# A change to a kernel

A Trainium2 kernel in raw Bass. Each change is traced through the code before it is run; then its result is given, and at the end why.

## The inputs

From the reference program:

~~~python
D_MODEL = 1024
BATCH = 1
SEQ = 256
DEPTH = 2
CHUNK = 64
HEAD_DIM = 64
N_MIXERS = 4
HEADS_PER_GROUP = 4
GROUP_W = HEADS_PER_GROUP * HEAD_DIM
D_MIX = N_MIXERS * GROUP_W
Q_BLOCK = 128
SWA_KV_HEADS = 2
SWA_WINDOW_CHUNKS = 2
KV_W_SWA = SWA_KV_HEADS * HEAD_DIM
CHUNK_LEFT = 8
REL_CLIP = 128
ALIBI_MAX_BIAS = 8.0
D_FF_DENSE = 2816
N_EXPERTS = 8
TOP_K = 2
D_FF_EXPERT = 3584
RMS_EPS = 1e-6
COL_SIZES = (GROUP_W, GROUP_W, GROUP_W,
             GROUP_W, KV_W_SWA, KV_W_SWA,
             GROUP_W, GROUP_W, GROUP_W,
             GROUP_W, GROUP_W, GROUP_W, HEADS_PER_GROUP)
IN_COLS = sum(COL_SIZES)
kernel_name = "hybrid_chunk_causal_parallel_heads_moe"
_drawn_inputs = setup_inputs
def setup_inputs(seed: int = 0) -> dict:
    key = jax.random.key(seed)
    ks = jax.random.split(key, 20)
    n_dense = (DEPTH + 1) // 2
    n_moe = DEPTH // 2
    nrm = jax.random.normal
    f32 = jnp.float32
    return {
        "x": nrm(ks[0], (BATCH, SEQ, D_MODEL), f32),
        "g_mix": 1.0 + 0.02 * nrm(ks[1], (DEPTH, D_MODEL), f32),
        "w_in": nrm(ks[2], (DEPTH, D_MODEL, IN_COLS), f32) * D_MODEL ** -0.5,
        "b_f": jnp.linspace(2.0, 6.0, HEADS_PER_GROUP, dtype=f32)[None, :] + 0.1 * nrm(ks[3], (DEPTH, HEADS_PER_GROUP), f32),
        "g_q": 1.0 + 0.02 * nrm(ks[4], (DEPTH, 3, HEAD_DIM), f32),
        "g_k": 1.0 + 0.02 * nrm(ks[5], (DEPTH, 3, HEAD_DIM), f32),
        "swa_sinks": 0.5 * nrm(ks[6], (DEPTH, HEADS_PER_GROUP), f32),
        "rel_bias": 0.5 * nrm(ks[7], (DEPTH, HEADS_PER_GROUP, 2 * REL_CLIP + 1), f32),
        "g_out": 1.0 + 0.02 * nrm(ks[8], (DEPTH, N_MIXERS, GROUP_W), f32),
        "w_out": nrm(ks[9], (DEPTH, D_MIX, D_MODEL), f32) * D_MIX ** -0.5,
        "g_ffn": 1.0 + 0.02 * nrm(ks[10], (DEPTH, D_MODEL), f32),
        "w_ff_gate": nrm(ks[11], (n_dense, D_MODEL, D_FF_DENSE), f32) * D_MODEL ** -0.5,
        "w_ff_up": nrm(ks[12], (n_dense, D_MODEL, D_FF_DENSE), f32) * D_MODEL ** -0.5,
        "w_ff_down": nrm(ks[13], (n_dense, D_FF_DENSE, D_MODEL), f32) * D_FF_DENSE ** -0.5,
        "w_router": nrm(ks[14], (n_moe, D_MODEL, N_EXPERTS), f32) * D_MODEL ** -0.5,
        "w_exp_gate": nrm(ks[15], (n_moe, N_EXPERTS, D_MODEL, D_FF_EXPERT), f32) * D_MODEL ** -0.5,
        "w_exp_up": nrm(ks[16], (n_moe, N_EXPERTS, D_MODEL, D_FF_EXPERT), f32) * D_MODEL ** -0.5,
        "w_exp_down": nrm(ks[17], (n_moe, N_EXPERTS, D_FF_EXPERT, D_MODEL), f32) * D_FF_EXPERT ** -0.5,
    }
def setup_inputs(seed=0):
    import zlib
    import numpy as np
    out = dict(_drawn_inputs(seed))
    spreads = {}
    factors = {'g_q': 2.763, 'swa_sinks': 4.963}
    for name, (base, spread) in spreads.items():
        noise = np.random.default_rng([zlib.crc32(name.encode()), seed]).standard_normal(out[name].shape)
        drawn = base * np.exp(spread * noise) if base else spread * noise
        out[name] = __import__('jax').numpy.asarray(drawn.astype(out[name].dtype))
    for name, factor in factors.items():
        out[name] = (out[name] * factor).astype(out[name].dtype)
    return out
~~~

## The kernel

This version passes the check below. Parts that the changes do not touch are left out, as marked.

~~~python
from contextlib import ExitStack
import numpy as np
import concourse.bass as bass
from concourse import mybir
ALU = mybir.AluOpType
ACT = mybir.ActivationFunctionType
AX = mybir.AxisListType
F32 = mybir.dt.float32
F32R = mybir.dt.float32r
I32 = mybir.dt.int32
ds = bass.ds
P = 128
T = 256
NT = T // P
D = 1024
KD = D // P
L = 2
H = 4
# ... lines 19 to 25 left out
E = 8
# ... lines 27 to 29 left out
SC = 3 * P
# ... lines 31 to 35 left out
YB = (6, 4)
UNIT = 4096
LINE = 128
# ... lines 39 to 50 left out
SETS = [[(8, 2, 3), (0, 1, 6)], [(4, 5, 0), (2, 3, 6)]]
HIGH = [(4, 5, 7), (1, 8, 7)]
UNITS = {g: [(0, 512, 0), (0, 512, 1)] + ([] if g == "B" else [(512, COLS[g] - 512, 0), (512, COLS[g] - 512, 1)])
         for g in ORDER}
FT = 512
# ... lines 56 to 77 left out
C_ID, C_UP, C_NEGLOW = 0, 128, 128 + 257
C_AMASK = C_NEGLOW + 256
C_ANEG, C_CAUSAL, C_BLOCK = C_AMASK + SC, C_AMASK + 2 * SC, C_AMASK + 3 * SC
C_ALIBI = C_AMASK + 4 * SC
C_IOTA = C_ALIBI + H * SC
C_REV = C_IOTA + P
C_TOK = C_REV + E
C_ALL = C_TOK + NT
C_FEW = C_UP
C_ROUTE = C_FEW + KD * P
# ... lines 88 to 118 stand in the diff
SOFT = [g for g in ORDER if g != "A"]
FIRST_OUT = [("D", 0), ("A", 0)]
# ... lines 121 to 127 stand in the diff
    c[:, C_ID:C_ID + P] = p == np.arange(P)[None]
    c[:, C_UP:C_UP + 257] = p <= np.arange(257)[None] - 1
    c[:, C_NEGLOW:C_NEGLOW + 256] = -(p >= np.arange(256)[None] - P).astype(np.float32)
    col = np.arange(SC)[None]
    s, t = np.where(col < 256, p, p + P), np.where(col < 256, col, col - P)
    c[:, C_AMASK:C_AMASK + SC] = s < t
    c[:, C_ANEG:C_ANEG + SC] = np.where(s < t, 0.0, NEG)
# ... lines 135 to 145 left out
def trunk(nc, x_in, g_mix, w_in, b_f, g_q, g_k, swa_sinks, rel_bias, g_out, w_out, g_ffn,
          w_ff_gate, w_ff_up, w_ff_down, w_router, w_exp_gate, w_exp_up, w_exp_down, consts, out):
    with ExitStack() as ctx:
        def sb(name, shape, dt=F32):
            return ctx.enter_context(nc.sbuf_tensor(name, shape, dt))
# ... lines 151 to 179 left out
        con, con_r = sb_both("con", [P, C_ALL])
# ... lines 181 to 212 left out
        rinv = sb("rinv", [P, NT * H])
        esink = sb("esink", [P, NT * H])
# ... lines 215 to 222 stand in the diff
        dm = sb("dm", [P, NT])
        em = sb("em", [P, NT])
        em1 = sb("em1", [P, NT])
# ... lines 226 to 233 stand in the diff
        def scratch(l, n, size=H * SC):
            at = WIN[l]["D"] + n * H * SC
            return wmem[:, at:at + size]
        assert 4 * H * SC <= KD * COLS["D"]
        Lbufs, L2s, pTs, tabCs = [[scratch(l, n).rearrange("p (h c) -> p h c", h=H) for l in range(L)] for n in range(4)]
        spbs = [scratch(l, 2, NT * H * P).rearrange("p (n c) -> p n c", c=P) for l in range(L)]
        hankels = [wmem[:, HANKEL[l]:HANKEL[l] + H * T].rearrange("p (h c) -> p h c", h=H) for l in range(L)]
# ... lines 241 to 252 left out
        xeh_r = [slots(qf_r, 0), slots(hf_r, 0)]
        xel_r = [slots(qf_r, 1), slots(hf_r, 1)]
# ... lines 255 to 257 left out
        order = [ps[:, 0, 4 * E:5 * E], ps[:, 0, 8 * E:9 * E]]
        total = ps[:, 0, 9 * E:10 * E]
        back = con[:, C_BACK:C_BACK + T]
        rows = con[:, C_ROWS:C_ROWS + D]
        ye = con[:, C_YE:C_YE + D]
        few_r = con_r[:, C_FEW:C_FEW + KD * P].rearrange("p (k t) -> p k t", t=P)
        def table(at, *shape):
            n = 1
            for size in shape:
# ... lines 267 to 277 stand in the diff
        hid = [sq[:], obuf[:].rearrange("p a b -> p (a b)")]
        def few_hidden(a, bufs, low):
            return a[:, bufs, :].rearrange("p (b a t) -> p b a t", a=2, t=FEW)[:, :, low, :]
# ... lines 281 to 299 left out
        hi_ready = [sem(f"high_{kind}_ready") for kind in ("gate", "up", "down")]
# ... lines 301 to 357 left out
        r_dve = sem("router_dve_step")
# ... lines 359 to 362 left out
        gx_full = sem("gather_done")
        gx_dve = sem("gather_low_ready")
        gx_act = sem("gather_high_ready")
# ... lines 366 to 371 left out
        idx_full = sem("row_numbers_summed")
# ... lines 373 to 376 left out
        ye_dve = sem("expert_out_read_dve")
        ye_act = sem("expert_out_read_act")
        placing = sem("experts_placing_step")
        placed_ready = sem("experts_placed")
        fold_act = sem("few_upper_half_moved")
        fold_dve = sem("few_halves_added")
# ... lines 383 to 387 left out
            eng.wait_ge(tr_free[n % 2], l * (NFILL // 2) + n // 2 + 1)
# ... lines 389 to 395 stand in the diff
        EXPERT_STEPS = FE // FT
        assert FD == (DENSE_STEPS - 1) * FT + FT // 2 and DENSE_STEPS % 2 == 0 and EXPERT_STEPS % 2 == 1
        MOE_STEPS = E * EXPERT_STEPS
        def steps(eng, one, n, first, use):
            if n == DENSE_STEPS:
                for s in range(n):
                    one(s, s % 2, first + s, use + s // 2)
# ... lines 403 to 428 left out
        def scale_qk(eng, l, gi, g, t):
# ... lines 430 to 436 left out
            for b0, b1, s in ((0, 2, sq_), (2, nb, sk_)):
                dst = qkT[:, gi % 2, b0:b1, t * P:(t + 1) * P]
                src = bank((g, "qk", t))[:, b0 * P:b1 * P].rearrange("p (b c) -> p b c", c=P)
                if t == 0:
                    ins = eng.tensor_scalar(dst, src, s, None, ALU.mult)
                else:
                    ins = eng.activation(dst, src, ACT.Copy, scale=s)
            ins.then_inc(tr_free[FILL[g, "qk", t] % 2], 1)
# ... lines 445 to 566 left out
        def _(pe):
# ... lines 568 to 831 left out
            def gate_up(l, i, step, bufs, src, t, cols, count, kinds=(0, 1)):
                for kind in kinds:
# ... lines 834 to 836 left out
                    for k in range(KD):
                        if t == 0 and k % 2 == 0:
                            pe.wait_ge(lo_ready[kind], step * QUARTERS + (k // 2 + 1))
                        xhk, xlk = src[0][:, k, t * P:(t + 1) * P], src[1][:, k, t * P:(t + 1) * P]
# ... lines 841 to 865 left out
            def all_tokens(l, n, first_step, use):
                src = (xh_r, hT_r)
                def one(s, i, step, use_):
# ... lines 869 to 900 left out
            pe.transpose(ps[:, 0, 0:G_FFN], grow[0:G_FFN, :], con[0:G_FFN, C_ID:C_ID + G_FFN]).then_inc(gains_T, 1)
# ... lines 902 to 904 left out
            every = up[:, P + 1:2 * P + 1]
# ... lines 906 to 916 left out
            pe.wait_ge(r_dve, R_MASK[0])
            pe.matmul(order[0], up[:, 1:P + 1], mask[:, 0, :], start=True, stop=True)
            pe.matmul(ps[:, 0, 8 * E:10 * E].rearrange("p (a e) -> p a e", e=E), every,
                      mask[:, 0:1, :].broadcast_to([P, 2, E]), start=True, stop=False, skip_group_check=True).then_inc(r_pe, 1)
# ... lines 921 to 926 left out
            pe.wait_ge(r_dve, R_MASK[1])
            pe.matmul(order[1], up[:, 1:P + 1], mask[:, 1, :], start=False, stop=True, skip_group_check=True)
            pe.matmul(total, every, mask[:, 1, :], start=False, stop=True, skip_group_check=True).then_inc(r_pe, 1)
# ... lines 930 to 932 left out
            def index(n, m):
                pe.wait_ge(sel_ready, n)
                for t in range(NT):
                    mm = pe.matmul(index_bank(m), sel[:, t, :], con[:, C_TOK + t:C_TOK + t + 1],
                                   start=(t == 0), stop=(t == NT - 1))
# ... lines 938 to 944 stand in the diff
                        mm = pe.transpose(ps[:, 2 * ((m + 1 + half) % 2) + 1, b * P:b * P + slots_],
                                          rows[0:slots_, k * P:(k + 1) * P], ident[0:slots_, 0:slots_])
                    mm.then_inc(gx_full, 1)
            def back_transposes():
                pe.wait_ge(ye_dve, E - 1)
# ... lines 950 to 952 left out
            def half_up(m, kind):
# ... lines 954 to 958 left out
                if kind == 1:
                    for n in range(1, E):
                        if m == INDEX_AT[n] + 1:
                            pe.wait_ge(idx_ready, n)
                        if m == ROWS_AT[n] + 1:
                            pe.wait_ge(gx_dve, n * KD + KD // 2)
                        if m == ROWS_AT[n] + 2:
                            pe.wait_ge(gx_dve, n * KD + KD)
                for k in range(KD):
                    if kind == 0 and m == 0:
# ... lines 969 to 980 stand in the diff
                mm.then_inc((g_full, u_full)[kind], 2)
            def few_transposes(m):
                pe.wait_ge(h_ready, (DENSE_STEPS + m) * 2 + 2)
                for b in range(FT // P):
                    mm = pe.transpose(ps[:, 2 * (m % 2), b * FEW:(b + 1) * FEW], hid[m % 2][0:FEW, b * P:(b + 1) * P],
# ... lines 986 to 992 stand in the diff
                    pe.wait_ge(lo_ready[2], step * QUARTERS + b + 1)
                    both = hh_r[:, i, b * P:(b + 1) * P]
                    for half in range(2):
                        o, c = ps[:, YB[1] + half, :], slice(half * 512, (half + 1) * 512)
# ... lines 997 to 1021 left out
                                  start=True, stop=True).then_inc(e_full, 1)
# ... lines 1023 to 1040 stand in the diff
            def slots_path():
                for m in range(MOE_STEPS):
                    half_up(m, 0)
                    for n in range(1, E):
                        if m == INDEX_AT[n]:
                            index(n, m)
# ... lines 1047 to 1054 left out
                        slot_down(m - 1)
                        slot_transposes(m)
# ... lines 1057 to 1063 stand in the diff
            def tokens_path():
                pe.wait_ge(all_low, 1)
                pe.wait_ge(gx_dve, KD)
                pe.wait_ge(x_added, 4)
                all_tokens(1, MOE_STEPS, DENSE_STEPS, DENSE_STEPS // 2)
            pe.wait_ge(r_dve, R_COUNT)
            by_most(pe, slots_path, tokens_path)
        @block.scalar
        def _(act):
            def norm_read(l, name, i):
# ... lines 1074 to 1077 left out
                for b in range(4):
                    k = 4 * (i % 2) + b
                    c = (G_FFN if y else G_MIX) + l * KD + k
                    ins = act.activation((xh_r if parts else hT)[:, k, t * P:(t + 1) * P],
                                         bank((name, i))[:, b * P:(b + 1) * P], ACT.Copy, scale=gT[:, c:c + 1])
                ins.then_inc(xh_ready if parts else tr_free[1], 1)
# ... lines 1084 to 1135 left out
            def softmax(l, g, h):
                if h == 0:
                    act.wait_ge(m_ready, 3 * l + SOFT.index(g) + 1)
                for t in range(NT):
                    c0, c1 = (0, P) if t == 0 else (P, SC)
                    n = t * H + h
                    ins = act.activation(Lbufs[l][:, h, c0:c1], Lbufs[l][:, h, c0:c1], ACT.Exp, bias=nm[:, n:n + 1],
# ... lines 1143 to 1163 left out
            def read_oT(l, g):
                filled(act, l, (g, "oT"))
                for kk in range(2):
                    k = 2 * CAT[g] + kk
                    c = G_OUT + l * 8 + k
                    ins = act.activation(oT[:, :, k * P:(k + 1) * P],
# ... lines 1170 to 1270 left out
            def all_tokens(l, n, first_step, use):
                def one(s, i, step, use_):
# ... lines 1273 to 1277 left out
                    after = FT if s is None else hidden_cols(s + 1, l == 0)
# ... lines 1279 to 1288 left out
            act.wait_ge(r_dve, R_DIFF)
            act.activation(em[:], dm[:], ACT.Exp).then_inc(r_act, 1)
            def gather_high(n, half, bank_):
                q = GATHERED[n]
                act.wait_ge(gx_full, n * 2 + half + 1)
# ... lines 1294 to 1300 stand in the diff
                act.activation(back, ps[:, 4, 0:T], ACT.Copy).then_inc(gx_back, 1)
            def read_out(q):
                if q == LAST:
                    act.wait_ge(out_full, 2)
                else:
# ... lines 1306 to 1312 stand in the diff
                ins.then_inc(ye_act, 1)
            def fold(m, kind):
                i = m % 2
                act.wait_ge((g_full, u_full)[kind], (DENSE_STEPS + m) * 2 + 2)
# ... lines 1317 to 1323 stand in the diff
                act.activation(few_hidden(hh_r, m % 2, 0), ps[:, 2 * (m % 2), 0:4 * FEW].rearrange("p (b t) -> p b t", t=FEW),
                               ACT.Copy).then_inc(hh_ready, 2)
            def slots_path():
# ... lines 1327 to 1339 stand in the diff
                        high(1, 1 - i, 1, step + 1, (step + 1) // 2)
                    if m in READ_AT:
# ... lines 1342 to 1348 stand in the diff
                    fetched = [n for n in range(1, E) if m == ROWS_AT[n]]
                    for n in fetched:
                        gather_high(n, 0, 2 * (1 - i) + 1)
                    if m + 1 < MOE_STEPS:
# ... lines 1353 to 1359 stand in the diff
                act.wait_ge(gx_dve, KD)
                act.activation(xh_r, hT[:], ACT.Copy).then_inc(all_high, 1)
                act.activation(lg2[:, 0, 0:NT], dm[:], ACT.Copy).then_inc(ye_act, E - 1)
                all_tokens(1, MOE_STEPS, DENSE_STEPS, DENSE_STEPS // 2)
            gather_high(0, 0, 4)
            gather_high(0, 1, 5)
            act.wait_ge(r_dve, R_COUNT)
            by_most(act, slots_path, tokens_path)
        @block.gpsimd
        def _(pool):
# ... lines 1370 to 1373 left out
            def rstd(mean, total, scale, out_, part, ready, value):
                pool.tensor_scalar(mean, total, scale, EPS, ALU.mult, ALU.add).then_inc(part, 1)
# ... lines 1376 to 1403 left out
            def relative_table(l):
# ... lines 1405 to 1409 left out
                for h in range(H):
                    for c0, c1 in ((0, P), (P, SC)):
# ... lines 1412 to 1414 left out
                        ins = pool.tensor_tensor(tabCs[l][:, h, c0:c1], backward,
                                                 con[:, C_BLOCK + c0:C_BLOCK + c1], ALU.add)
                ins.then_inc(s_tabm, 1)
# ... lines 1418 to 1439 left out
            def place_experts():
                rev = con[:, C_REV:C_REV + E]
                count = [0]
                def done(ins):
                    count[0] += 1
# ... lines 1445 to 1468 stand in the diff
                if n > 1:
# ... lines 1470 to 1472 left out
            def keep(q):
                pool.wait_ge(ye_dve, q + 1)
                pool.wait_ge(ye_act, q + 1)
# ... lines 1476 to 1493 left out
        def _(dve):
            def router_rows(t):
                dve.wait_ge(rx_ready, NT * (2 * L - 1) + t + 1)
                dve.tensor_scalar(xs[:, t, :], x[:, t, :], rx[:, 2 * L - 1, t:t + 1], None, ALU.mult).then_inc(xs_ready, 1)
            def norm_read(l, name, parts):
                c0 = (G_FFN if name == "y" else G_MIX) + l * KD
                if name == "y" and l == 0:
                    for i in parts:
                        t = i // 2
                        dve.wait_ge(xh_ready, i + 1)
                        for b in range(4):
                            k = 4 * (i % 2) + b
                            ins = dve.scalar_tensor_tensor(
# ... lines 1507 to 1509 left out
                        ins.then_inc(tr_free[i % 2], 1)
                    return
                for i in parts:
                    t = i // 2
                    filled(dve, l, (name, i))
                    dve.tensor_tensor(hT[:, 0:4, t * P:(t + 1) * P], bank((name, i)).rearrange("p (b c) -> p b c", c=P),
                                      spread(gT[:, c0:c0 + 4], 4, P), ALU.mult).then_inc(tr_free[0], 1)
            def spread(ap, n, width):
                return ap.unsqueeze(2).broadcast_to([P, n, width])
            def other_gains():
# ... lines 1520 to 1522 left out
                dve.tensor_scalar(gT[:, G_Q:G_K], gT[:, G_Q:G_K], SCALE, None, ALU.mult).then_inc(gains, 1)
                dve.wait_ge(gains, 3)
            def x_low(l, t):
                dve.wait_ge(hx_high, NT * l + t + 1)
                cols = slice(t * P, (t + 1) * P)
                dve.tensor_tensor(xs_low[l][:, :, cols], hT[:, :, cols], xs_high[l][:, :, cols], ALU.subtract).then_inc(hx_low, 1)
            def w_in_low(l, g, q):
                dve.wait_ge(w_high, NQ * l + 4 * SPLIT.index(g) + q + 1)
# ... lines 1531 to 1544 left out
            def scale_unit(l, g, u):
# ... lines 1546 to 1554 left out
                if g == "B":
                    for half in range(2):
                        src = pbank(m)[:, half * P:(half + 1) * P].rearrange("p (b c) -> p b c", c=HD)
                        dst = stage[:, u, 0:2 * P].rearrange("p (b a c) -> p b a c", b=2, a=2)[:, :, half, :]
# ... lines 1559 to 1584 left out
            def table_d(l):
                dve.wait_ge(s_con, 16)
                dve.wait_ge(sc_full, l * NSU + SUSE["Dsum"] + 1)
                for c0, c1 in ((0, P), (P, SC)):
                    ins = dve.tensor_tensor(L2s[l][:, :, c0:c1], ps[:, 2:2 + H, 0:c1 - c0],
# ... lines 1590 to 1593 left out
            def softmax_logits(l, g):
# ... lines 1595 to 1597 left out
                if g == "B":
                    table = con[:, C_ALIBI:C_ALIBI + H * SC].rearrange("p (h c) -> p h c", h=H)
# ... lines 1600 to 1779 left out
            def hidden_scaled(scale, t, done, cols):
                dve.wait_ge(silu_ready, done)
                dve.wait_ge(u_full, done)
                dve.scalar_tensor_tensor(out=hid[t][:, 0:cols], in0=ps[:, 2 * t + 1, 0:cols], scalar=scale,
                                         in1=hid[t][:, 0:cols], op0=ALU.mult, op1=ALU.mult).then_inc(h_ready, 1)
            def hidden_low(bufs, done, count, cols):
                dve.wait_ge(hh_ready, done)
                dve.tensor_tensor(hl_r[:, bufs, 0:cols], ps[:, 2 * bufs, 0:cols], hh_r[:, bufs, 0:cols],
                                  ALU.subtract).then_inc(hl_ready, count)
            def all_tokens(l, n, first_step, use):
                def one(s, i, step, use_):
# ... lines 1791 to 1796 left out
                    after = FT if s is None else hidden_cols(s + 1, l == 0)
# ... lines 1798 to 1804 left out
            def select(n):
                iota = con[:, C_IOTA:C_IOTA + P]
                q = GATHERED[n]
                if n == 1:
                    dve.wait_ge(placed_ready, 1)
                for t in range(NT):
                    at, gate = slots_at[:, t, q:q + 1], gates_at[:, t, q:q + 1]
                    ins = dve.tensor_scalar(sel[:, t, :], iota, at, None, ALU.is_equal)
                    if q == LAST:
                        ins = dve.tensor_scalar(selg[:, t, :], iota, at, gate, ALU.is_equal, ALU.mult)
                ins.then_inc(sel_ready, 1)
            routed = [0]
            def done(ins):
                routed[0] += 1
                ins.then_inc(r_dve, 1)
                dve.wait_ge(r_dve, routed[0])
            def largest_two(t):
                rev, given = con[:, C_REV:C_REV + E], ps[:, t, 0:E]
# ... lines 1823 to 1842 left out
            def share_gates():
                dve.wait_ge(r_act, 1)
                done(dve.tensor_scalar(em1[:], em[:], 1.0, None, ALU.add))
                done(dve.reciprocal(p1[:], em1[:]))
                done(dve.tensor_tensor(p2[:], em[:], p1[:], ALU.mult))
                done(dve.tensor_tensor(one2, mask[:], one1, ALU.subtract))
                done(dve.tensor_tensor(gates, one1, spread(p1[:], NT, E), ALU.mult))
# ... lines 1850 to 1860 stand in the diff
                add_out(1, 1)
                number(0)
                norm_read(1, "y", (2,))
                router_rows(1)
# ... lines 1865 to 1877 stand in the diff
                assert routed[0] == R_DIFF
            dve.wait_ge(gains_T, 1)
# ... lines 1880 to 1882 left out
            all_tokens(0, DENSE_STEPS, 0, 0)
            for t in range(NT):
                dve.wait_ge(d_full, 2 * DENSE_STEPS - 1 + t)
                for half in range(2):
                    xt = x[:, t, half * 512:(half + 1) * 512]
                    dve.tensor_tensor(xt, ps[:, YB[t] + half, :], xt, ALU.add).then_inc(x_added, 1)
# ... lines 1889 to 1894 left out
            def places():
                rev = con[:, C_REV:C_REV + E].unsqueeze(1).broadcast_to([P, NT, E])
                count = [0]
                def done(ins):
                    count[0] += 1
                    ins.then_inc(pos_step, 1)
                    dve.wait_ge(pos_step, count[0])
# ... lines 1902 to 1913 left out
            def add_picked(t):
                dve.wait_ge(s_pick, 16 * 2 * (t + 1))
                for j in range(2):
                    if j:
                        dve.wait_ge(x_added, 4 + (E - 1) * (2 * t + 1))
                    dve.scalar_tensor_tensor(out=x[:, t, :], in0=xs[:, j, :], scalar=share[:, j, t:t + 1], in1=x[:, t, :],
                                             op0=ALU.mult, op1=ALU.add).then_inc(x_added, E - 1)
                dve.wait_ge(x_added, 4 + (E - 1) * (2 * t + 2))
                dve.tensor_copy(other[:, 0:1], share[:, 0, 0:1]).then_inc(pick_added, 1)
            def gather_low(n, half, bank_):
                q = GATHERED[n]
                dve.wait_ge(gx_act, n * KD + 4 * half + 4)
# ... lines 1926 to 1940 stand in the diff
                    return
                if q == LAST:
                    dve.wait_ge(out_full, 1)
                else:
                    dve.wait_ge(d_full, (DENSE_STEPS + AT[q, EXPERT_STEPS - 1] + 1) * 2)
                if q:
# ... lines 1947 to 1959 stand in the diff
                dve.wait_ge(hh_ready, (DENSE_STEPS + m) * 2 + 2)
                dve.tensor_tensor(few_hidden(hh_r, m % 2, 1), ps[:, 2 * (m % 2), 0:4 * FEW].rearrange("p (b t) -> p b t", t=FEW),
                                  few_hidden(hh_r, m % 2, 0), ALU.subtract).then_inc(hl_ready, 2)
            def add_out_slots():
                for half, banks in ((0, 4), (1, 0)):
                    for t in range(NT):
                        xt = x[:, t, half * 512:(half + 1) * 512]
                        dve.wait_ge(e_full, 2 * half + t + 1)
                        dve.tensor_tensor(xt, ps[:, banks + t, :], xt, ALU.add).then_inc(x_added, 1)
            def slots_path():
# ... lines 1970 to 1982 stand in the diff
                        hidden(i, step * 2 + 2, 2, FT)
                    for n in range(1, E):
                        if m == INDEX_AT[n]:
                            row_numbers(n, m)
                    if m + 1 < MOE_STEPS:
# ... lines 1988 to 1994 stand in the diff
                    fetched = [n for n in range(1, E) if m == ROWS_AT[n]]
                    for n in fetched:
                        gather_low(n, 0, 2 * (1 - i) + 1)
                    if m + 1 < MOE_STEPS:
# ... lines 1999 to 2001 left out
                    for n in range(1, E):
                        if m == SELECT_AT[n]:
# ... lines 2004 to 2011 stand in the diff
                dve.wait_ge(placed_ready, 1)
                m = 0
                while m < MOE_STEPS:
                    q, n = STREAM[m][0], 1
                    while m + n < MOE_STEPS and STREAM[m + n][0] == q:
                        n += 1
                    ins = dve.tensor_tensor(shares[:, :, m:m + n], gates_at[:, :, q:q + 1].broadcast_to([P, NT, n]),
                                            spread(rx[:, 2 * L - 1, :], NT, n), ALU.mult)
                    m += n
                ins.then_inc(shares_step, 1)
                dve.wait_ge(shares_step, 1)
            def tokens_path():
                dve.tensor_copy(other[:], p1[:]).then_inc(idx_ready, E - 1)
                dve.tensor_copy(r1[:], p1[:]).then_inc(ye_dve, E - 1)
# ... lines 2026 to 2028 left out
                dve.tensor_tensor(hT_r[:], hT[:], xh_r, ALU.subtract).then_inc(all_low, 1)
# ... lines 2030 to 2032 left out
                for half in range(2):
                    for t in range(NT):
                        if not half:
                            dve.wait_ge(d_full, (DENSE_STEPS + MOE_STEPS) * 2 - 1 + t)
                        xt = x[:, t, half * 512:(half + 1) * 512]
                        dve.tensor_tensor(xt, ps[:, YB[t] + half, :], xt, ALU.add).then_inc(x_added, 1)
# ... lines 2039 to 2045 left out
def kernel(**inputs):
# ... lines 2047 to 2054 left out
    for name, value in given.items():
        a = _np.ascontiguousarray(value)
        arrays[f"in_{name}_dram"] = a
        args.append(nc.dram_tensor(f"in_{name}_dram", a.shape, _mybir.dt.from_np(a.dtype), kind="ExternalInput").ap())
    for i, (shape, dtype) in enumerate(_OUTS):
        dt = _mybir.dt.from_np(_np.dtype(dtype))
        args.append(nc.dram_tensor(f"out_{i}_dram", shape, dt, kind="ExternalOutput").ap())
# ... lines 2062 to 2065 left out
~~~

## The check

Each version is built for the chip and then run in the instruction-level simulator with its race detector on. The run must end, and the outputs must be finite and agree with the reference within bounds. A version can fail by a data race, a semaphore race, a deadlock, NaN or inf, wrong values, a read of memory that it has not written, or a refusal by the build. The simulator fills memory that was never written with NaN and refuses most reads of bytes that still belong to an earlier tile. The race detector takes semaphore waits and drains, with what follows from them, as order. Queue order serves between TensorE's matmuls and transposes, except in the row-tile case below; on another engine it does not order a compute instruction's write after an earlier compute instruction's read, whatever the distance. It also counts as data races, when nothing orders them, two engines on one PSUM bank and 32-partition quadrant, reads included; two matmuls from different row tiles of one tiling mode into one bank and quadrant; and two Pool instructions in which different Q7 cores both read or both write the same 16 partitions, the cores being counted from each operand's start partition. A wait on an engine's compute instruction covers its earlier compute instructions. Most reads of SBUF or PSUM bytes last written under another tensor's name are refused, padding included.

## Change 1, to the kernel above

~~~diff
--- before.py
+++ after.py
@@ -88,31 +88,33 @@
 C_YE = C_ALIBI + H * SC - P * (KD + 2 + KD)
 C_BACK = C_YE + D
 C_ROWS = C_BACK + T
-assert C_ROUTE + 244 <= C_YE and C_ROWS + D == C_IOTA and C_FEW % LINE == 0
+assert C_ROUTE + 252 <= C_YE and C_ROWS + D == C_IOTA and C_FEW % LINE == 0
 FEW = P // 2
+KEY0 = 4.0 * (T + 1)
 LAST = E - 1
-SMALL = E - 2
+SMALL = [2, 6]
+BIG = [q for q in range(E) if q not in SMALL]
 STEPS_OF = FE // FT
-BIG = [q for q in range(E) if q != SMALL]
+NFEW = len(SMALL) * STEPS_OF
+FEW_FROM, FEW_TO = 5, 49
 def stream():
-    big = [(q, s) for q in BIG for s in range(STEPS_OF)]
-    order = []
-    for n, one in enumerate(big):
-        order.append(one)
-        if n % (E - 2) == E - 3 and n // (E - 2) < STEPS_OF:
-            order.append((SMALL, n // (E - 2)))
-    return order
+    few = [FEW_FROM + (2 * j * (FEW_TO - FEW_FROM) + NFEW - 1) // (2 * (NFEW - 1)) for j in range(NFEW)]
+    big, small = [iter([(q, s) for q in group for s in range(STEPS_OF)]) for group in (BIG, SMALL)]
+    return [next(small if m in few else big) for m in range(E * STEPS_OF)]
 STREAM = stream()
 AT = {one: m for m, one in enumerate(STREAM)}
 assert len(STREAM) == E * STEPS_OF == len(AT)
-GATHERED = [BIG[0], SMALL] + BIG[1:]
+def few_number(m):
+    q, s = STREAM[m]
+    return SMALL.index(q) * STEPS_OF + s
+GATHERED = sorted(range(E), key=lambda q: AT[q, 0])
 GATHER = {q: n for n, q in enumerate(GATHERED)}
-ROWS_AT = {n: AT[q, 0] - 2 for n, q in enumerate(GATHERED) if n}
-INDEX_AT = {n: max(m - 2, ROWS_AT.get(n - 1, 2) + 1) for n, m in ROWS_AT.items()}
-SELECT_AT = {n: max(m - 3, INDEX_AT.get(n - 1, 1)) for n, m in INDEX_AT.items()}
+ROWS_AT = {n: AT[q, 0] - (4 if q in BIG[2:] else 2) for n, q in enumerate(GATHERED) if n}
+INDEX_AT = {n: max(m - 2, ROWS_AT.get(n - 1, 1) + 1) for n, m in ROWS_AT.items()}
+SELECT_AT = {n: max(m - 3, INDEX_AT.get(n - 1, 0)) for n, m in INDEX_AT.items()}
 READ_AT = {AT[q, STEPS_OF - 1] + 1: q for q in range(E - 1)}
 assert [READ_AT[m] for m in sorted(READ_AT)] == list(range(E - 1))
-assert all(ROWS_AT[n] < INDEX_AT[n + 1] for n in range(1, E - 1)) and SELECT_AT[1] > 0
+assert all(ROWS_AT[n] < INDEX_AT[n + 1] for n in range(1, E - 1))
 G_MIX, G_FFN, G_OUT, G_Q, G_K = 0, L * KD, 2 * L * KD, 3 * L * KD, 3 * L * KD + 3 * L
 G_ALL = G_K + 3 * L
 NORMED = {(g, u): n for n, (g, u) in enumerate((g, u) for g in ORDER if g != "A" for u in range(2))}
@@ -121,7 +123,7 @@
 LAST_OUT = [("B", 1), ("C", 1)]
 EXPS = {"D": 0, "A": H, "C": H + 1, "B": 2 * H + 1}
 NEXP = 3 * H + 1
-R_MASK, R_COUNT, R_DIFF, R_ALL = (9, 19), 24, 26, 38
+R_MASK, R_COUNT, R_DIFF, R_ALL = (9, 19), 28, 30, 43
 def shape_constants():
     c = np.zeros((P, C_ALL), np.float32)
     p = np.arange(P)[:, None]
@@ -215,8 +217,8 @@
         lg2 = sb("lg2", [P, NT, E])
         tmp = sb("tmp", [P, NT, E])
         mask = sb("mask", [P, NT, E])
-        route = sb("route", [P, 4, NT, E])
-        slot, one1, one2, gates = [route[:, i, :, :] for i in range(4)]
+        route = sb("route", [P, 9, E])
+        slot, one1, one2, gates = [route[:, 2 * i:2 * i + 2, :] for i in range(4)]
         m1 = sb("m1", [P, NT])
         m2 = sb("m2", [P, NT])
         r1 = sb("r1", [P, NT])
@@ -226,8 +228,7 @@
         p1 = sb("p1", [P, NT])
         p2 = sb("p2", [P, NT])
         most = sb("most", [P, 1])
-        least = sb("least", [P, 1])
-        key = sb("key", [P, E])[:]
+        key = sb("key", [P, 2, E])
         cmax = sb("cmax", [P, 1], I32)
         expert = sb("expert", [P, E], I32)
         ps = ctx.enter_context(nc.psum_tensor("ps", [P, 8, 512], F32))
@@ -267,11 +268,11 @@
                 n *= size
             a = con[:, C_ROUTE + at:C_ROUTE + at + n]
             return a if len(shape) == 1 else a.rearrange("p (a e) -> p a e", e=shape[-1])
-        placed = table(0, 8, E)
+        placed = table(0, 9, E)
         slots_at, first_at, second_at, gates_at = [placed[:, 2 * i:2 * i + 2, :] for i in range(4)]
-        moved, weighed = table(64, 8, E - 1), table(120, 8, E)
-        is_few, behind, rev_few, few_rev, fewest = (table(184 + 8 * i, E) for i in range(5))
-        where = table(232, E)
+        less_one, less_two, weighed = table(72, 9, E - 1), table(135, 9, E - 2), table(72, 9, E)
+        is_few, behind, rev_few = table(189, 2, E), table(205, 2, E), table(221, 2, E)
+        few_rev, fewest, ends, spare = (table(237 + 2 * i, 2) for i in range(4))
         shares = con[:, C_FEW:C_FEW + NT * E * STEPS_OF].rearrange("p (t m) -> p t m", t=NT)
         hh_r = vbuf_r[:].rearrange("p a b c -> p a (b c)")
         hl_r = stage_r
@@ -389,7 +390,7 @@
         def bank(name):
             return ps[:, 6 + FILL[name] % 2, :]
         def index_bank(m):
-            return ps[:, YB[1] if m < AT[SMALL, 0] else 2 * ((m + 1) % 2) + 1, 0:1]
+            return ps[:, YB[1] if m < AT[SMALL[0], 0] else 2 * ((m + 1) % 2) + 1, 0:1]
         def pbank(m):
             return ps[:, m % 2, :]
         DENSE_STEPS = FD // FT + 1
@@ -938,7 +939,7 @@
                 mm.then_inc(idx_full, 1)
             def row_transposes(n, m):
                 pe.wait_ge(s_rows, 16 * n)
-                slots_ = FEW if GATHERED[n] == SMALL else P
+                slots_ = FEW if GATHERED[n] in SMALL else P
                 for half in range(2):
                     for b in range(4):
                         k = 4 * half + b
@@ -969,12 +970,13 @@
                         pe.wait_ge(gx_dve, k + 1)
                     if k % 2 == 0:
                         pe.wait_ge(lo_ready[kind], (DENSE_STEPS + m) * QUARTERS + k // 2 + 1)
-                    if q == SMALL:
+                    if q in SMALL:
                         both = few_r[:, k, :]
                         pe.matmul(o, both, hi[:, k, :], start=(k == 0), stop=False)
                         mm = pe.matmul(o, both, lo[:, k, :], start=False, stop=(k == KD - 1))
                         continue
-                    xhk, xlk = xeh_r[q % 2][:, k, :], xel_r[q % 2][:, k, :]
+                    buf = BIG.index(q) % 2
+                    xhk, xlk = xeh_r[buf][:, k, :], xel_r[buf][:, k, :]
                     pe.matmul(o, xhk, hi[:, k, :], start=(k == 0), stop=False)
                     pe.matmul(o, xhk, lo[:, k, :], start=False, stop=False)
                     mm = pe.matmul(o, xlk, hi[:, k, :], start=False, stop=(k == KD - 1))
@@ -986,7 +988,9 @@
                                       ident[0:FEW, 0:FEW])
                 mm.then_inc(t_full, 2)
             def few_down(m):
-                s, i, step = STREAM[m][1], m % 2, DENSE_STEPS + m
+                (q, s), i, step = STREAM[m], m % 2, DENSE_STEPS + m
+                if few_number(m) == STEPS_OF:
+                    pe.wait_ge(ye_dve, SMALL[0] + 1)
                 hi, lo = weight(HIGH[1][2], 2, FT), weight(SETS[1][i][2], 2, FT)
                 pe.wait_ge(hl_ready, step * 2 + 2)
                 for b in range(FT // P):
@@ -1023,18 +1027,18 @@
             def slot_down(m, part_of=None):
                 q, s = STREAM[m]
                 step = DENSE_STEPS + m
-                if q == SMALL:
+                if q in SMALL:
                     few_down(m)
                     return
                 if s == 0 and m:
-                    before = BIG.index(q)
-                    pe.wait_ge(ye_dve, before)
-                    pe.wait_ge(ye_act, before)
+                    before = BIG[BIG.index(q) - 1]
+                    pe.wait_ge(ye_dve, before + 1)
+                    pe.wait_ge(ye_act, before + 1)
                 if m == 0:
                     pe.wait_ge(x_added, 4)
                 down(1, m % 2, step, m % 2, 0, FT, step * 2 + 2, 2, first=(s == 0), part_of=part_of)
             def slot_transposes(m):
-                if STREAM[m][0] == SMALL:
+                if STREAM[m][0] in SMALL:
                     few_transposes(m)
                 else:
                     transposes(m % 2, FT, (DENSE_STEPS + m) * 2 + 2, 2)
@@ -1057,7 +1061,7 @@
                     for n in range(1, E):
                         if m == ROWS_AT[n]:
                             row_transposes(n, m)
-                    if m == AT[LAST, 3]:
+                    if m == AT[LAST, 5]:
                         back_transposes()
                 last_down()
                 scatter()
@@ -1294,7 +1298,7 @@
                 for b in range(4):
                     k = 4 * half + b
                     c = G_FFN + KD + k
-                    dst, slots_ = (few_r[:, k, 0:FEW], FEW) if q == SMALL else (xeh_r[q % 2][:, k, :], P)
+                    dst, slots_ = (few_r[:, k, 0:FEW], FEW) if q in SMALL else (xeh_r[BIG.index(q) % 2][:, k, :], P)
                     act.activation(dst, ps[:, bank_, b * P:b * P + slots_], ACT.Copy, scale=gT[:, c:c + 1]).then_inc(gx_act, 1)
             def read_back():
                 act.wait_ge(back_full, 1)
@@ -1306,7 +1310,7 @@
                     act.wait_ge(d_full, (DENSE_STEPS + AT[q, EXPERT_STEPS - 1] + 1) * 2)
                 if q:
                     act.wait_ge(s_kept, 16 * q)
-                if q == SMALL:
+                if q in SMALL:
                     ins = act.activation(ye[0:FEW, :], ps[FEW:P, YB[1]:YB[1] + 2, :].rearrange("p a b -> p (a b)"), ACT.Copy)
                 else:
                     ins = act.activation(ye[:, 512:1024], ps[:, 7, :], ACT.Copy)
@@ -1317,7 +1321,7 @@
                 act.activation(hid[1 - i if kind else i][0:FEW, :], ps[FEW:P, 2 * i + kind, :], ACT.Copy).then_inc(fold_act, 1)
             def few_silu(m):
                 a = hid[m % 2][0:FEW, :]
-                act.wait_ge(fold_dve, 2 * STREAM[m][1] + 1)
+                act.wait_ge(fold_dve, 2 * few_number(m) + 1)
                 act.activation(a, a, ACT.Silu).then_inc(silu_ready, 2)
             def few_hidden_high(m):
                 act.wait_ge(t_full, (DENSE_STEPS + m) * 2 + 2)
@@ -1327,13 +1331,13 @@
                 for m in range(MOE_STEPS):
                     q = STREAM[m][0]
                     i, step = m % 2, DENSE_STEPS + m
-                    if q == SMALL:
+                    if q in SMALL:
                         fold(m, 0)
                     else:
                         silu(i, step * 2 + 2, 2, FT)
                     if m + 1 < MOE_STEPS:
                         high(1, 1 - i, 0, step + 1, (step + 1) // 2)
-                    if q == SMALL:
+                    if q in SMALL:
                         few_silu(m)
                         fold(m, 1)
                     if m + 1 < MOE_STEPS:
@@ -1342,7 +1346,7 @@
                         read_out(READ_AT[m])
                     if m + 1 == MOE_STEPS:
                         high(1, i, 2, step, step // 2, last=True)
-                    if q == SMALL:
+                    if q in SMALL:
                         few_hidden_high(m)
                     else:
                         hidden_high(i, step * 2 + 2, 2, FT)
@@ -1353,7 +1357,7 @@
                         high(1, i, 2, step, step // 2)
                     for n in fetched:
                         gather_high(n, 1, 2 * i + 1)
-                    if m == AT[LAST, 3]:
+                    if m == AT[LAST, 5]:
                         read_back()
                 read_out(LAST)
             def tokens_path():
@@ -1445,24 +1449,24 @@
                     ins.then_inc(placing, 1)
                     pool.wait_ge(placing, count[0])
                 pool.wait_ge(r_dve, R_ALL)
-                done(pool.tensor_tensor(where, behind, rev, ALU.subtract))
-                done(pool.tensor_scalar(where, where, float(E), None, ALU.add))
-                done(pool.tensor_scalar(few_rev[:, 0:1], few_rev[:, 0:1], -1.0, float(E), ALU.mult, ALU.add))
-                pool.tensor_copy(expert[:, 0:SMALL], where[:, 0:SMALL])
-                pool.tensor_copy(expert[:, SMALL:LAST], few_rev[:, 0:1])
-                done(pool.tensor_copy(expert[:, LAST:E], where[:, SMALL:LAST]))
-                every = route[:].rearrange("p i t e -> p (i t) e")
-                here, after = every[:, :, 0:E - 1], every[:, :, 1:E]
-                done(pool.tensor_tensor(moved, after, here, ALU.subtract))
-                done(pool.tensor_tensor(moved, moved, behind[:, 0:E - 1].unsqueeze(1).broadcast_to([P, 8, E - 1]), ALU.mult))
-                done(pool.tensor_tensor(moved, moved, here, ALU.add))
-                pool.tensor_copy(placed[:, :, 0:SMALL], moved[:, :, 0:SMALL])
-                pool.tensor_copy(placed[:, :, LAST:E], moved[:, :, SMALL:LAST])
-                done(pool.tensor_tensor(weighed, every, is_few.unsqueeze(1).broadcast_to([P, 8, E]), ALU.mult))
-                for n in (4, 2):
-                    done(pool.tensor_tensor(weighed[:, :, 0:n], weighed[:, :, 0:n], weighed[:, :, n:2 * n], ALU.add))
-                pool.tensor_tensor(placed[:, :, SMALL:LAST], weighed[:, :, 0:1], weighed[:, :, 1:2], ALU.add) \
-                    .then_inc(placed_ready, 1)
+                done(pool.tensor_scalar(route[:, 8, :], rev, -1.0, float(E), ALU.mult, ALU.add))
+                last = route[:]
+                for i, less in ((0, less_one), (1, less_two)):
+                    n = E - 1 - i
+                    here, after = last[:, :, 0:n], last[:, :, 1:n + 1]
+                    done(pool.tensor_tensor(less, after, here, ALU.subtract))
+                    done(pool.tensor_tensor(less, less, behind[:, i:i + 1, 0:n].broadcast_to([P, 9, n]), ALU.mult))
+                    done(pool.tensor_tensor(less, less, here, ALU.add))
+                    last = less
+                for j, q in enumerate(BIG):
+                    ins = pool.tensor_copy(placed[:, :, q:q + 1], less_two[:, :, j:j + 1])
+                done(ins)
+                for i, q in enumerate(SMALL):
+                    done(pool.tensor_tensor(weighed, route[:], is_few[:, i:i + 1, :].broadcast_to([P, 9, E]), ALU.mult))
+                    for n in (4, 2):
+                        done(pool.tensor_tensor(weighed[:, :, 0:n], weighed[:, :, 0:n], weighed[:, :, n:2 * n], ALU.add))
+                    done(pool.tensor_tensor(placed[:, :, q:q + 1], weighed[:, :, 0:1], weighed[:, :, 1:2], ALU.add))
+                pool.tensor_copy(expert[:], placed[:, 8, :]).then_inc(placed_ready, 1)
             place_experts()
             def gather(n):
                 pool.wait_ge(idx_ready, n)
@@ -1850,11 +1854,14 @@
                 done(dve.tensor_tensor(tmp[:], one2, spread(p2[:], NT, E), ALU.mult))
                 done(dve.tensor_tensor(gates, gates, tmp[:], ALU.add))
                 rev = con[:, C_REV:C_REV + E]
-                done(dve.tensor_reduce(fewest[:, 0:1], key[:, 1:E], AX.X, ALU.min))
-                done(dve.tensor_scalar(is_few, key, fewest[:, 0:1], None, ALU.is_equal))
-                done(dve.tensor_tensor(rev_few, is_few, rev, ALU.mult))
-                done(dve.tensor_reduce(few_rev[:, 0:1], rev_few, AX.X, ALU.max))
-                done(dve.tensor_scalar(behind, rev, few_rev[:, 0:1], None, ALU.is_le))
+                done(dve.tensor_tensor(is_few, key[:], fewest.unsqueeze(2).broadcast_to([P, 2, E]), ALU.is_equal))
+                done(dve.tensor_tensor(rev_few, is_few, rev.unsqueeze(1).broadcast_to([P, 2, E]), ALU.mult))
+                done(dve.tensor_reduce(few_rev, rev_few, AX.X, ALU.max))
+                dve.tensor_tensor(ends[:, 0:1], few_rev[:, 0:1], few_rev[:, 1:2], ALU.min).then_inc(r_dve, 1)
+                routed[0] += 1
+                done(dve.tensor_tensor(ends[:, 1:2], few_rev[:, 0:1], few_rev[:, 1:2], ALU.max))
+                done(dve.tensor_tensor(behind, rev.unsqueeze(1).broadcast_to([P, 2, E]), ends.unsqueeze(2).broadcast_to([P, 2, E]),
+                                       ALU.is_le))
                 assert routed[0] == R_ALL
             def router():
                 largest_two(0)
@@ -1865,13 +1872,17 @@
                 largest_two(1)
                 number(1)
                 dve.tensor_reduce(most[:], total, AX.X, ALU.max).then_inc(r_dve, 1)
-                dve.tensor_reduce(least[:], total[:, 1:E], AX.X, ALU.min).then_inc(r_dve, 1)
-                dve.scalar_tensor_tensor(out=key, in0=total, scalar=float(E), in1=con[:, C_REV:C_REV + E], op0=ALU.mult,
-                                         op1=ALU.subtract).then_inc(r_dve, 1)
-                routed[0] += 3
+                rev = con[:, C_REV:C_REV + E]
+                dve.tensor_scalar(key[:, 1, :], rev, 0.5, KEY0, ALU.mult, ALU.add).then_inc(r_dve, 1)
+                routed[0] += 2
                 dve.wait_ge(r_dve, routed[0])
-                done(dve.scalar_tensor_tensor(out=cmax[:], in0=least[:], scalar=float(P // FEW), in1=most[:],
-                                              op0=ALU.mult, op1=ALU.max))
+                done(dve.scalar_tensor_tensor(out=key[:, 0, :], in0=total, scalar=-4.0, in1=key[:, 1, :], op0=ALU.mult, op1=ALU.add))
+                done(dve.tensor_reduce(fewest[:, 0:1], key[:, 0, 1:E], AX.X, ALU.max))
+                done(dve.scalar_tensor_tensor(out=key[:, 1, :], in0=key[:, 0, :], scalar=fewest[:, 0:1], in1=key[:, 0, :],
+                                              op0=ALU.is_lt, op1=ALU.mult))
+                done(dve.tensor_reduce(fewest[:, 1:2], key[:, 1, 1:E], AX.X, ALU.max))
+                done(dve.tensor_scalar(spare[:, 0:1], fewest[:, 1:2], -1.0, KEY0 + P - 4 * FEW + 0.5, ALU.mult, ALU.add))
+                done(dve.tensor_tensor(cmax[:], spare[:, 0:1], most[:], ALU.max))
                 assert routed[0] == R_COUNT
                 done(dve.tensor_tensor(dm[:], m2[:], m1[:], ALU.subtract))
                 done(dve.tensor_tensor(dm[:], dm[:], rx[:, 2 * L - 1, :], ALU.mult))
@@ -1926,15 +1937,16 @@
                 for b in range(4):
                     k = 4 * half + b
                     c = G_FFN + KD + k
-                    if q == SMALL:
+                    if q in SMALL:
                         dst, high_, slots_ = few_r[:, k, FEW:P], few_r[:, k, 0:FEW], FEW
                     else:
-                        dst, high_, slots_ = xel_r[q % 2][:, k, :], xeh_r[q % 2][:, k, :], P
+                        buf = BIG.index(q) % 2
+                        dst, high_, slots_ = xel_r[buf][:, k, :], xeh_r[buf][:, k, :], P
                     dve.scalar_tensor_tensor(out=dst, in0=ps[:, bank_, b * P:b * P + slots_],
                                              scalar=gT[:, c:c + 1], in1=high_, op0=ALU.mult, op1=ALU.subtract) \
                         .then_inc(gx_dve, 1)
             def read_out(q):
-                if q == SMALL:
+                if q in SMALL:
                     dve.wait_ge(ye_act, q + 1)
                     dve.tensor_tensor(ye[0:FEW, :], ps[0:FEW, YB[1]:YB[1] + 2, :].rearrange("p a b -> p (a b)"), ye[0:FEW, :],
                                       ALU.add).then_inc(ye_dve, 1)
@@ -1947,13 +1959,13 @@
                     dve.wait_ge(s_kept, 16 * q)
                 dve.tensor_copy(ye[:, 0:512], ps[:, 6, :]).then_inc(ye_dve, 1)
             def fold(m, kind):
-                i, n = m % 2, 2 * STREAM[m][1] + kind + 1
+                i, n = m % 2, 2 * few_number(m) + kind + 1
                 a = hid[1 - i if kind else i][0:FEW, :]
                 dve.wait_ge(fold_act, n)
                 dve.tensor_tensor(a, ps[0:FEW, 2 * i + kind, :], a, ALU.add).then_inc(fold_dve, 1)
             def few_product(m):
-                i, s = m % 2, STREAM[m][1]
-                dve.wait_ge(fold_dve, 2 * s + 2)
+                i = m % 2
+                dve.wait_ge(fold_dve, 2 * few_number(m) + 2)
                 dve.wait_ge(silu_ready, (DENSE_STEPS + m) * 2 + 2)
                 dve.tensor_tensor(hid[i][0:FEW, :], hid[1 - i][0:FEW, :], hid[i][0:FEW, :], ALU.mult).then_inc(h_ready, 2)
             def few_hidden_low(m):
@@ -1970,13 +1982,13 @@
                 for m in range(MOE_STEPS):
                     q, s = STREAM[m]
                     i, step = m % 2, DENSE_STEPS + m
-                    if q == SMALL:
+                    if q in SMALL:
                         fold(m, 0)
                     if m + 1 < MOE_STEPS:
                         low(1, 1 - i, 0, step + 1)
                     if m + 1 == MOE_STEPS:
                         low(1, i, 2, step, last=True)
-                    if q == SMALL:
+                    if q in SMALL:
                         fold(m, 1)
                         few_product(m)
                     else:
@@ -1988,7 +2000,7 @@
                         low(1, 1 - i, 1, step + 1)
                     if m in READ_AT:
                         read_out(READ_AT[m])
-                    if q == SMALL:
+                    if q in SMALL:
                         few_hidden_low(m)
                     else:
                         hidden_low(i, step * 2 + 2, 2, FT)
@@ -2004,8 +2016,8 @@
                             select(n)
                     if m == AT[BIG[1], 3]:
                         places()
-                    if q == LAST and s in (3, 5):
-                        add_picked((s - 3) // 2)
+                    if m >= MOE_STEPS - 3 and m + 1 < MOE_STEPS:
+                        add_picked(m - (MOE_STEPS - 3))
                 read_out(LAST)
                 add_out_slots()
             def spread_shares():
~~~

### Trace

1. Hunks, in order:
 - Schedule constants: two few-slot experts, SMALL = [2, 6]; new STREAM, GATHERED, ROWS_AT, INDEX_AT, SELECT_AT. The check `SELECT_AT[1] > 0` goes.
 - R_COUNT, R_DIFF, R_ALL become 28, 30, 43.
 - `route` becomes [P,9,E], `key` [P,2,E], `least` goes; tables in `con` are re-laid (`weighed` over `less_one`/`less_two`).
 - `index_bank` now compares with AT[SMALL[0],0].
 - PE: row_transposes, half_up operands (`BIG.index(q) % 2`), few_down wait, slot_down waits, back_transposes moved.
 - ACT and DVE: `q in SMALL`, `few_number` in the fold counts, read_back moved.
 - Pool: place_experts rewritten. DVE: router and share_gates rewritten, add_picked moved.

2. Schedule by hand. STEPS_OF = 7, NFEW = 14. The few steps are m = 5, 8, 12, 15, 19, 22, 25 (q=2) and 29, 32, 35, 39, 42, 46, 49 (q=6). The big experts start at q0:0, q1:9, q3:18, q4:28, q5:38, q7:48 and end at 7, 17, 27, 37, 47, 55. GATHERED = [0,2,1,3,4,6,5,7]. ROWS_AT for n=1..7 = 3, 7, 14, 24, 27, 34, 44. INDEX_AT = 2, 5, 12, 22, 25, 32, 42. SELECT_AT = 0, 2, 9, 19, 22, 29, 39. READ_AT keys are 8, 18, 26, 28, 38, 48, 50 for q=0..6, ascending. The asserts hold, 24 < 25 being the tightest.

3. Router counts. Old R_COUNT 24 minus 4 leaves 20 after `number(1)`. New: two increments (22), then six `done` (28). Two for dm give 30. share_gates has seven, giving 37, then is_few, rev_few, few_rev, two for ends, behind: 43. Counts agree.

4. Is the selection right? key0 = 1028 - 4c + 0.5 rev, with rev = E - e (1..7 for experts 1..7), so counts dominate and ties are distinct. `is_lt` times key0 zeroes the winner; the next maximum is second fewest. spare = 4c - 127.5 - 0.5 rev: c = 64 gives at most 128, c = 65 at least 129. The threshold separates the cases.

5. Placement. `behind[0]` starts at the higher few index and `behind[1]` at the lower, so deletion in that order is right. `weighed` (72..144) overlays the head of `less_two` (135..189), but `done(ins)` waits for the copies first. Expert 0 stays at BIG[0]. The row of numbers is written by `route[:, 8, :]` before it is read. Table end: 243 + 2 = 245, within 252; 1152 + 252 = 1404 <= C_YE = 1409.

6. few_down's accumulators, banks 4 and 5: the second small expert starts at m=29, downed in PE iteration 30. `pe.wait_ge(ye_dve, SMALL[0] + 1)` waits for 3. DVE's read of q=2 itself waits `ye_act, q + 1`, so both reads are covered. Banks 6/7: slot_down for q=3 waits ye_dve and ye_act 2, reached at m=18; no cycle.

7. Fetched operands: the big buffers alternate 0,1,0,1,0,1. q3's gather at 14 follows q0's last use at 7; q4 at 24 follows 17. `few_r` is refilled at 27, after q2's last use at 25. ACT's `gx_full` wait covers these, since PE matmuls complete in order.

8. Now the shared PSUM banks for row transposes. `ps[:, 2 * ((m + 1 + half) % 2) + 1, ...]`: half 0 goes to the other step's up bank, half 1 to the step's own. The release waits sit in half_up under `if kind == 1`: at ROWS_AT+1 for KD/2, at ROWS_AT+2 for all KD.
 n=1: m=3, banks 1 then 3; bank 1 released at m=4, bank 3 at m=5.
 n=4: m=24, half 0 in bank 2*(25%2)+1 = 3, half 1 in bank 2*(26%2)+1 = 1. Bank 3 is released at m=25 kind 1 (gx_dve 36), and the wait for the reads of bank 1 stands at m=26 kind 1 (gx_dve 40).

9. Does any `index` write land in between? index_bank(m) for m >= 5 is 2*((m+1)%2)+1.
 n=2, m=5: bank 1; bank 1 of the m=3 fetch was released at m=4. Closed.
 n=5, m=25: bank 2*(26%2)+1 = 1. That is the bank holding half 1 of the n=4 fetch from m=24, one step earlier. The matmul writes column 0 on all 128 partitions, the same column as the first transposed block.

10. What orders it? In slots_path, PE runs `half_up(m, 0)` and then `index(n, m)`; the full-fetch wait is in half_up(26, 1), and even the half wait is in half_up(25, 1), after index. `index` waits only `sel_ready, n`, and select(5) is issued by DVE at m=22, earlier. half_up(25, 0) waits lo_ready[0] for step 25, produced by DVE `low(1, 1 - i, 0, step + 1)` early in m=24, while gather_low(4, 1) is near the end of m=24. ACT's gather_high(4, 1) is likewise last in that iteration, after its gate weights for step 25. slot_transposes(24) waits h_ready, also before the gathers. Some lines of half_up are left out; a first-step wait there would not apply, m=25 being step 6 of q=2.

11. Did the earlier schedule have this? There only n=2 had INDEX = ROWS(previous)+1 (4 to 5), and m=5 < 6 sent it to bank 4. Other pairs were further apart (14 to 20, 22 to 28). The new n=5 is the first adjacent pair beyond the bank-4 range.

12. Consequence: PE writes bank 1 while ACT or DVE may still read it, on every quadrant. The Trainium skill's PSUM page counts any two engines on one bank and quadrant as a collision, whatever the address. If index lands first, column 0 of the first transposed block is also spoiled.

13. Remaining places. back_transposes at 54 waits ye_dve 7 (reached at 50). add_picked at 53 and 54 keeps order t=0, 1. fold counts 2*few_number+kind+1 run 1..28 in order. select(1) at m=0 waits placed_ready, which Pool raises without needing slots_path. The order of gathers and keeps on Pool is left out; the schedule permits a consistent one.

14. Weighing: routing and counts hold and no cycle appears. The unordered reuse of bank 1 at m=25 lacks a wait on every schedule of the slots path. The forecast is a data race there, ahead of any wrong value.

Verdict before the run: it fails with a data race (chance of passing: 9 in 100).

### Result

The version failed with a data race.

~~~text
PsumBankConflict: PSUM bank conflict (core 0): Activation READ(ps) and the earlier PE WRITE(ps) both use PSUM bank 1, partitions 0-31, and nothing orders them: the earlier instruction is PE instruction #3627 and engine Activation is only synchronized with PE instructions through #3609.
Prior Instruction I-5394 :  PE Matmult out=[dt.float32@ps_set+512:[[4096, 128], [1, 1]]] in=[dt.float32@con_set+3850:[[3851, 128], [1, 1]], dt.float32@osq_set+128:[[512, 128], [1, 128]]] start_tensor_calc=False stop_tensor_calc=True tile_size=(128, 128) tile_position=(0, 0)  update:S[row_numbers_summed]++1
Current Instruction I-10288 : ACT Activation wait:S[gather_done]>=10 out=[dt.float32r@hT_rounded_set+512:[[2048, 128], [1, 128]]] in=[dt.float32@ps_set+512:[[4096, 128], [1, 128]], 0, dt.float32@gT_set+28:[[60, 128], [1, 1]], 0] func=ActivationFunctionType.Copy  update:S[gather_high_ready]++1
~~~

## Trying a fix

Steps 8 to 12 found it: PE #3627 is `index(5, 25)`, writing bank 1 (`ps_set+512`); Activation, waiting `gather_done` >= 10, is the half 1 read of n=4, synchronized only through #3609. The repair must give that index a released bank, so INDEX_AT[5] moves to 26.

~~~diff
--- before.py
+++ after.py
@@ -111,5 +111,5 @@
 GATHER = {q: n for n, q in enumerate(GATHERED)}
 ROWS_AT = {n: AT[q, 0] - (4 if q in BIG[2:] else 2) for n, q in enumerate(GATHERED) if n}
-INDEX_AT = {n: max(m - 2, ROWS_AT.get(n - 1, 1) + 1) for n, m in ROWS_AT.items()}
+INDEX_AT = {n: max(m - 2, ROWS_AT.get(n - 1, 0) + 2) for n, m in ROWS_AT.items()}
 SELECT_AT = {n: max(m - 3, INDEX_AT.get(n - 1, 0)) for n, m in INDEX_AT.items()}
 READ_AT = {AT[q, STEPS_OF - 1] + 1: q for q in range(E - 1)}
~~~

INDEX_AT becomes 2, 5, 12, 22, 26, 32, 42; only n=5 moves, and SELECT_AT[5] becomes 23. `index(5, 26)` writes bank 3, whose fetched half was released by gx_dve 36 in half_up(25, 1) and whose up values by h_ready. The rows are still taken at 27. The left-out order of gathers and keeps on Pool remains a small deadlock risk, and a later fault could have been hidden. Chance of passing: 83 in 100.

The patched version passed the check.

The run confirms that moving index 5 to step 26 removes the reported pair and brings no deadlock; the patched version was not run on a chip. It cures the fault: the index write now follows the existing release of its bank. `ROWS_AT` and both few-slot experts stay. Given up is one step of lead, since index 5 comes one step before its rows, not two. No other adjacent pair shows this slip.

## Why change 1 failed

The deciding rule, one engine per bank and quadrant unless ordered, comes from the check and from the Trainium skill's PSUM page, which reports an error and wrong data on trn2 when two such accesses meet, so on a chip the fetched rows could come out wrong. Before the change, the one adjacent pair had its index in bank 4, apart from the fetched halves, and the other pairs had steps enough between them for the release.

The trace in hindsight. Steps 8 to 10 decided it, and they hold. Recounted: the stream, ROWS_AT, INDEX_AT and READ_AT lists, 28/30/43, the 128 and 129 of step 4, and 1404 against 1409. Before the change the pairs after the first adjacent one lay six or seven steps apart.

Step 10 leaned on left-out lines of half_up, `transposes`, `low` and DVE's second gather; the message settles the missing order for ACT. Step 4's rev values and step 13's Pool order also rest on left-out lines; the pass of the patched version shows no checker fault there.

To carry over. When a change to a schedule moves work that shares PSUM banks chosen by step parity, recompute for each adjacent pair the bank of every half and the step of the wait that releases it, and compare that with the step and place of the next writer.
